# A change to a kernel

A Trainium2 kernel in raw Bass. Each change is traced through the code before it is run; then its result is given, and at the end why.

## The inputs

From the reference program:

~~~python
D_MODEL = 1024
BATCH = 1
SEQ = 256
DEPTH = 2
GRID_W = 64
CTX_LEN = 256
N_EVEN = (DEPTH + 1) // 2
N_ODD = DEPTH // 2
EPS = 1e-6
ROPE_HEAD_DIM = 64
ROPE_FREQS = ROPE_HEAD_DIM // 4
ROPE_BASE = 10000.0
SC_WIDTH = D_MODEL // 2
DA_HEADS = 4
DA_HEAD_DIM = ROPE_HEAD_DIM
DA_V_DIM = 2 * DA_HEAD_DIM
DA_QK_WIDTH = DA_HEADS * 2 * DA_HEAD_DIM
DA_WIDTH = DA_HEADS * DA_V_DIM
Q_BLOCK = 128
EVEN_SPLITS = (SC_WIDTH, 2 * SC_WIDTH, 3 * SC_WIDTH, 3 * SC_WIDTH + DA_QK_WIDTH, 3 * SC_WIDTH + 2 * DA_QK_WIDTH)
EVEN_IN = 3 * SC_WIDTH + 2 * DA_QK_WIDTH + DA_WIDTH
EVEN_OUT = SC_WIDTH + DA_WIDTH
POOL_WINDOWS = (2, 4, 8, 16)
POOL_RADII = tuple(w // 2 for w in POOL_WINDOWS)
POOL_GROUPS = 4
POOL_WIDTH = D_MODEL // 2
POOL_GROUP_DIM = POOL_WIDTH // POOL_GROUPS
RET_HEADS = 4
RET_QK_DIM = ROPE_HEAD_DIM
RET_V_DIM = 2 * RET_QK_DIM
RET_QK_WIDTH = RET_HEADS * RET_QK_DIM
RET_WIDTH = RET_HEADS * RET_V_DIM
RET_CHUNK = 128
ODD_OUT = POOL_WIDTH + RET_WIDTH
TOP_K = 4
def setup_inputs(seed=0):
    out = dict(first_inputs(seed))
    for name, value in second_inputs(seed + 1).items():
        if name != "x":
            out[name + "_2"] = value
    return out
def setup_inputs(seed=0):
    import zlib
    import numpy as np
    out = dict(_drawn_inputs(seed))
    spreads = {}
    factors = {'da_q_norm': 5.52,
     'da_k_norm': 4.811,
     'da_lq1': 7.666,
     'da_lk1': 8.0,
     'da_lq2': 6.449,
     'da_lk2': 8.0,
     'da_subln_g': 2.728,
     'pool_scale': 3.641,
     'ret_gn_g': 6.269,
     'ffn_conv_b': 8.0,
     'g_post_mix_2': 2.937,
     'attn_norm_w_2': 2.945,
     'hgrn_lb_2': 3.703,
     'hgrn_norm_w_2': 6.402,
     'g_post_ffn_2': 4.393,
     'b_router_2': 4.231,
     'b_gu_2': 8.0,
     'b_down_2': 8.0}
    for name, (base, spread) in spreads.items():
        noise = np.random.default_rng([zlib.crc32(name.encode()), seed]).standard_normal(out[name].shape)
        drawn = base * np.exp(spread * noise) if base else spread * noise
        out[name] = __import__('jax').numpy.asarray(drawn.astype(out[name].dtype))
    for name, factor in factors.items():
        out[name] = (out[name] * factor).astype(out[name].dtype)
    return out
~~~

## The kernel

This version passes the check below. Parts that the changes do not touch are left out, as marked.

~~~python
from contextlib import ExitStack
import numpy as np
import concourse.bass as bass
from concourse import mybir
ALU = mybir.AluOpType
ACT = mybir.ActivationFunctionType
AX = mybir.AxisListType
F32 = mybir.dt.float32
I32 = mybir.dt.int32
P = 128
D = 1024
DC = D // P
S = 256
T2 = 512
FFN = 2816
FC = FFN // P
EPS = 1e-6
LAM0 = 0.2
NE = 32
# ... lines 20 to 25 stand in the diff
HC = 32
VEC = [("cin", 16), ("c2", 8), ("mod_b0", 48), ("n1_0", 8), ("n2_0", 8), ("scw", 12), ("qg", 1), ("kg", 1),
       ("lq1", 1), ("lk1", 1), ("lq2", 1), ("lk2", 1), ("subln", 1), ("hlb", 8),
       ("mod_b1", 48), ("mod_b2", 48), ("n1_1", 8), ("n2_1", 8),
       ("pscale", 4), ("decf", 4), ("decb", 4), ("gng", 1),
       ("fcw_0", 66), ("fcw_1", 66), ("fcb_0", 22), ("fcb_1", 22),
       ("gpm", 8), ("gqm", 8), ("anw", 4), ("hnw", 4), ("gpf", 8), ("gqf", 8),
       ("bgu", 512), ("bdn", 256)]
TAB = [("ones", 256), ("eps", 1), ("ident", 128), ("bd64", 128), ("rot", 128), ("cos", 256), ("sin", 256),
       ("tri", 128), ("hmask", 128), ("rbase", 256), ("iota", 2 * CAP), ("bidx", MAXB + 1),
       ("hreset", 256), ("fold4", NE), ("fold", 64)]
LATE = [("lncnt", 512), ("invc", 1024)]
def offsets(spec):
    at, out = 0, {}
    for name, n in spec:
        out[name] = (at, n)
        at += n
    return out, at
VOFF, NV = offsets(VEC)
TOFF, NT = offsets(TAB)
VLATE, TLATE = VOFF["mod_b1"][0], TOFF["tri"][0]
def tables():
# ... lines 48 to 66 left out
    q = np.arange(S)
    d = q[:, None] - q[None]
    cnt = ((d >= 0) & (d <= 128)).astype(np.float32) + ((d >= 0) & (d % 4 == 0)) + ((d >= 0) & (d % 16 == 0))
    cnt = cnt.reshape(2, P, S).transpose(1, 0, 2)
    t["lncnt"] = np.where(cnt > 0, np.log(np.maximum(cnt, 1.0)), -1e30).reshape(P, -1)
    t["rbase"] = q[None] - p[:, None]
    invc = np.stack([1.0 / (np.minimum(q + r + 1, S) - np.maximum(q - r, 0)) for r in (1, 2, 4, 8)])
    t["invc"] = np.broadcast_to(invc.reshape(1, -1), (P, 4 * S))
    t["iota"] = np.broadcast_to(np.arange(2 * CAP) % CAP, (P, 2 * CAP))
    t["bidx"] = np.broadcast_to(np.arange(MAXB + 1), (P, MAXB + 1))
    t["hreset"] = np.broadcast_to((q % HC != 0), (P, S))
    t["eps"] = np.full((P, 1), EPS)
    t["fold4"] = p[:, None] % NE == np.arange(NE)[None]
    t["fold"] = p[:, None] % 64 == np.arange(64)[None]
    return [np.ascontiguousarray(np.concatenate([np.asarray(t[n], np.float32).reshape(P, w) for n, w in spec], axis=1))
            for spec in (TAB, LATE)]
def program(nc, xin, vec, tab, late, brouter, mod_w, ev_w_in, ev_w_out, od_w_in, od_w_out, pool_w,
            ffn_w_up, ffn_w_down, w_ada, w_in2, w_out2, w_router, w_gu, w_down, out):
    with ExitStack() as ctx:
        def sb(name, shape, dt=F32):
# ... lines 87 to 97 stand in the diff
        gsc = sb("gsc", [P, 6, DC, 2])
        cs = sb("cs", [P, DC, 32])
        sel = sb("sel", [P, 64])
        sm = sb("sm", [P, 128])
        brow = sb("brow", [1, NE])
# ... lines 103 to 109 stand in the diff
            return vecs[:, at + a:at + (n if b is None else b)]
        def V1(name, i=0):
            return V(name, i, i + 1)
        def C(name, a=0, b=None):
            at, n = TOFF[name]
            return tabs[:, at + a:at + (n if b is None else b)]
        ident, ones, bd64, rotm = C("ident"), C("ones", 0, P), C("bd64"), C("rot")
        def late_row(i):
            return xT[:, i, S:T2]
        lncnt, invc = [[late_row(i) for i in r] for r in (range(2, 4), range(4, 8))]
        def Qh(h):
            return big[:, h, :]
        def Kh(h):
            return big[:, 4 + h, :]
        def Vt(tt):
            return big[:, 8 + tt, :]
        def Yc(j):
            return big[:, 12 + j, :]
        def Oh(h):
            return big[:, 16 + h, :]
        bank_full = [sem(f"bank_full{i}") for i in range(8)]
        bank_free = [sem(f"bank_free{i}") for i in range(8)]
        w_full = [sem(f"w_full{i}") for i in range(RING)]
        w_used = sem("w_used")
        names = {}
        def G(name):
            if name not in names:
                names[name] = sem(name)
            return names[name]
# ... lines 139 to 142 left out
        places = []
        ring_now = [RING]
        ring_use = [[0, -1] for _ in range(RING)]
        def place():
            i = min(range(ring_now[0]), key=lambda i: ring_use[i][1])
            uses, last = ring_use[i]
            ring_use[i] = [uses + 1, len(places)]
            places.append((i, uses, last))
            return i, uses
        def full(eng, key):
            b, n = turn[key]
            eng.wait_ge(bank_full[b], n + 1)
            return bank[b]
# ... lines 156 to 188 left out
        CAT2 = [half(32 + i) for i in range(8)]
        OA = QA
        OA_ALL = big[:, 0:2, :].rearrange("p a (b s) -> p (a b) s", s=S)
        OR = KA
        Y2 = [half(i) for i in range(8)]
        YF = CAT2
        KDT = [half(40), half(46)]
        AM = [half(41), half(47)]
        ST = [[big[:, 21 + n // 4, P * (n % 4):P * (n % 4) + P] for n in range(8)],
              [hT[:, 4 + n // 2, S + P * (n % 2):S + P * (n % 2) + P] for n in range(8)]]
        def a2_heads(tiles, u):
            qt, hs = A2[u]
            q0 = 64 * (hs[0] % 2)
            return tiles[q0:q0 + 64, hs[0] // 2:hs[0] // 2 + len(hs), P * qt:P * qt + P]
        def a2_turned(c):
            return (0, 1, 2, 3) if c < 2 else (0, 1, 4, 5)
        def a2_stat(u):
            return sm[:, 8 * (u % 4):8 * (u % 4) + 8]
        def DECAY(h):
            return sm[:, 64 + 8 * h:72 + 8 * h]
# ... lines 209 to 215 stand in the diff
        GL = big[:, 6, :]
        LI = big[:, 7, :]
        SI = big[:, 8, :]
        AV = big[:, 9, :]
        AC = big[:, 10, :]
# ... lines 221 to 228 stand in the diff
        posn = big[:, 13, 0:64].rearrange("p (t e) -> p t e", t=2)
        gate = big[:, 13, 64:128].rearrange("p (t e) -> p t e", t=2)
        offt = big[:, 13, 128:128 + MAXB + 1]
        lg = big[:, 13, 192:256].rearrange("p (t e) -> p t e", t=2)
        lr = big[:, 13, 256:320].rearrange("p (t e) -> p t e", t=2)
        msk = big[:, 13, 320:384].rearrange("p (t e) -> p t e", t=2)
        cum = big[:, 13, 384:416]
        rt = big[:, 13, 416:512]
        le = big[:, 14, 0:NE]
        le2 = big[:, 14, NE:2 * NE]
        col = big[:, 14, 2 * NE:2 * NE + 3]
        diag = big[:, 15, 0:2 * (MAXB + 1)]
        LP = GL[:, 0:S]
        pgain = sm[:, 112:120]
        NPAIR = FC
        HSUM = [wring[:, NARROW + i // 2, 1024 * (i % 2):1024 * (i % 2) + 1024].rearrange("p (k s) -> p k s", k=4)
                for i in range(4)]
        WSUM = [wring[:, NARROW + 2 + i, :].rearrange("p (t k n) -> p t k n", t=4, k=4) for i in range(2)]
        PART = [[wring[:, NARROW + 4, 768 * i + S * x:768 * i + S * x + S] for x in range(3)] for i in range(2)]
        COUT = [tmp[:, 4:6, :], big[:, 22:24, :]]
        PRODUCTS = {}
        order = 0
        for i in range(NPAIR + 1):
            for name in (("first", "t4", "t2", "t1", "b21", "t3") if i == 0 else
                         ("first", "b22", "t2", "t1", "b21", "t3", "t4")):
# ... lines 254 to 259 left out
        PAIR_SLOT = {}
        SUMMED = [(0, 5)] + [(1, part) for part in range(5)] + [(2, 1), (2, 2)]
        at_half = [wring[:, NARROW + i // 2, D * (i % 2):D * (i % 2) + D] for i in range(10)]
        MODW = at_half[0:3]
        LATEW, LATE_SUM = [wring[:, 9, 0:D], wring[:, 9, D:], wring[:, 10, 0:D]], [wring[:, 11, 0:D], wring[:, 11, D:]]
        ACC = [at_half[6:8], at_half[3:5], at_half[5:7], at_half[7:8], at_half[8:9], at_half[9:10],
# ... lines 266 to 272 left out
        MOE = {}
# ... lines 274 to 277 left out
        def _(pe):
            pending = [0]
            def mm(o, l, r, start, stop, inc=None):
                ins = pe.matmul(o, l, r, start=start, stop=stop, skip_group_check=True)
                if inc is not None:
                    ins.then_inc(inc, 1)
                elif pending[0]:
# ... lines 285 to 287 left out
            def claim(key, b=None):
                if b is None:
# ... lines 290 to 296 left out
            def slot(src):
                stream.append(src)
                i, uses = place()
                pe.wait_ge(w_full[i], 16 * (uses + 1))
                return wring[:, i, :]
# ... lines 302 to 324 left out
            def modulation(m, part):
                w = (mod_w[0], mod_w[1], w_ada[0])[m].rearrange("(p t) n -> p t n", t=8)
                bk, fl = claim(("mr", m, part), 7)
                for s in range(4):
                    ws = slot((w[:, 2 * s:2 * s + 2, D * part:D * part + D], 2048)).rearrange("p (k n) -> p k n", k=2)
                    for k in range(2):
                        t = 2 * s + k
                        for g in range(4):
                            mm(bk[32 * g:32 * g + 32, 0:256], cs[:, t, :], ws[:, k, 256 * g:256 * g + 256],
                               t == 0, t == 7, fl if t == 7 and g == 3 else None)
                    done()
            def reduce(m, part):
                i = SUMMED.index((m, part))
                ws = ACC[i]
# ... lines 339 to 342 left out
                for x, acc in enumerate(ws):
                    last = x == len(ws) - 1
# ... lines 345 to 348 left out
            def turn_rows(m, part):
                freed(pe, ("mr", m, part))
                bk, fl = claim(("mod", m, part), 6 if m == 0 or (m == 1 and part % 2 == 0) else 7)
                for i in range(2):
                    ins = pe.transpose(bk[:, P * i:P * i + P], rows[:, part % 2, P * i:P * i + P], ident)
                ins.then_inc(fl, 1)
            def project(keys, src, n, T, wait=True, first=0, tok0=0):
                ws = slot(src).rearrange("p (k n) -> p k n", k=8)
                for cc, key in enumerate(keys):
                    bk, fl = claim(key)
                    for k in range(DC):
                        if wait:
                            hwait(n, k)
                        mm(bk[:, 0:T], ws[:, k, P * cc:P * cc + P], hT[:, k, tok0:tok0 + T],
                           k == 0, k == DC - 1, fl if k == DC - 1 else None)
                done()
            def project_rows(tag, w, c0, n, tiles, cols=range(2)):
                for s in cols:
                    ws = slot(colsrc(w, c0 + 256 * s)).rearrange("p (k n) -> p k n", k=8)
                    for tt in tiles:
                        bk, fl = claim((tag, s, tt))
                        for k in range(DC):
                            hwait(n, k)
                            mm(bk[:, 0:256], hT[:, k, P * tt:P * tt + P], ws[:, k, :],
                               k == 0, k == DC - 1, fl if k == DC - 1 else None)
                    done()
            def contract(tag, w, srcs, T, waits, behind=None, between=None):
                ng = (len(srcs) + 7) // 8
                for pair in range(4):
                    b2 = [claim((tag, 2 * pair + cc)) for cc in range(2)]
                    for g in range(ng):
                        k0, k1 = 8 * g, min(8 * g + 8, len(srcs))
                        ws = slot(colsrc(w, 256 * pair, 256, k0, k1)).rearrange("p (k n) -> p k n", n=256)
                        for cc in range(2):
                            for k in range(k0, k1):
# ... lines 384 to 386 left out
                                mm(b2[cc][0][:, 0:T], ws[:, k - k0, P * cc:P * cc + P], srcs[k],
# ... lines 388 to 393 left out
            def ffn_seven(l, T):
# ... lines 395 to 400 left out
                def weights(ws, kh, nh):
                    return [ws[:, 4 * kh + k, P * nh:P * nh + P] for k in range(4)]
# ... lines 403 to 414 left out
                for i in range(NPAIR):
# ... lines 416 to 428 left out
                    product(i, "first", x0, weights(own[i], 0, 0), moving(0, 0), True)
# ... lines 430 to 448 left out
                PAIR_SLOT["down", l] = len(places)
# ... lines 450 to 478 left out
                ring_now[0] = RING
                PAIR_SLOT["back", l] = len(places) - 1
                for i in range(NARROW, RING):
# ... lines 482 to 538 left out
            def fill(u, held):
                ws = held.rearrange("p (k n) -> p k n", k=8)
                if u < 4:
                    bk, fl = claim(("v0", 1, u))
                    for k in range(DC):
                        mm(bk[:, 0:256], hT[:, k, P * u:P * u + P], ws[:, k, :], k == 0, k == DC - 1,
                           fl if k == DC - 1 else None)
                else:
                    part, j = FILL[u]
                    bk, fl = claim(("g", part, j))
                    for k in range(DC):
                        mm(bk[:, :], ws[:, k, P * (j % 2):P * (j % 2) + P], hT[:, k, :], k == 0, k == DC - 1,
                           fl if k == DC - 1 else None)
            for u in range(len(UNITS) + 2):
                if u < len(UNITS):
# ... lines 554 to 556 left out
                    elif u >= 4 and u % 2 == 0:
# ... lines 558 to 569 left out
            PAIR_SLOT["out"] = len(places)
            PAIR_SLOT["free"] = max(ring_use[i][1] for i in range(NARROW, RING)) + 1
# ... lines 572 to 617 left out
            ws = slot((pool_w[0].rearrange("g c d -> c g d"), 512))
            for g in range(4):
                pe.wait_ge(G("pooled"), g + 1)
                bk, fl = claim(("pw", g))
                mm(bk[:, 0:S], ws[:, P * g:P * g + P], RCAT[g], True, True, fl)
# ... lines 623 to 626 left out
            PAIR_SLOT["free_late"] = max(ring_use[i][1] for i in range(NARROW, RING)) + 1
# ... lines 628 to 658 left out
            def a_pv(pair):
# ... lines 660 to 663 left out
                for i in range(len(hs)):
                    for kt in range(qt + 1):
                        for u, (bk, fl) in zip(pair, bks):
                            h = A2[u][1][i]
                            q0 = 64 * (h % 2)
                            at = P * (i * (qt + 1) + kt)
                            last = i == len(hs) - 1 and kt == qt
                            mm(bk[q0:q0 + 64, P * i:P * i + P], VA[kt][:, 64 * h:64 * h + 64],
                               tmp[:, 4 + u % 2, at:at + P], i == 0 and kt == 0, last, fl if last else None)
# ... lines 673 to 733 left out
            contract("wo2", w_out2[0], CAT2, S, lambda k: pe.wait_ge(G("cat2"), k + 1))
            stat("post", ones, [hT[:, c, 0:S] for c in range(DC)], lambda c: freed(pe, ("wo2", c)))
# ... lines 736 to 766 left out
            turn_rows(2, 5)
            pe.wait_ge(G("mask"), 2)
            for tt in range(2):
                bk, fl = claim(("rank", tt))
                mm(bk[:, 0:NE], C("tri"), msk[:, tt, :], True, tt == 0, fl if tt == 0 else None)
                if tt:
                    mm(bk[:, 0:NE], ones, msk[:, 0, :], False, True, fl)
            bk, fl = claim("count")
            for tt in range(2):
                mm(bk[:, 0:NE], ones, msk[:, tt, :], tt == 0, tt == 1, fl if tt else None)
            turn_h2(1)
            pe.wait_ge(G("diag"), 1)
            bk, fl = claim("tab")
            mm(bk[:, 0:2 * (MAXB + 1)], ones, diag, True, True, fl)
            pe.wait_ge(G("gates"), 1)
            bk, fl = claim("gt")
            for tt in range(2):
                for r in range(4):
                    ins = mm(bk[NE * r:NE * r + NE, P * tt:P * tt + P], gate[:, tt, :], ident, tt == 0, tt == 1)
            ins.then_inc(fl, 1)
            base = len(stream)
# ... lines 788 to 796 stand in the diff
                if inc is not None:
                    ins.then_inc(inc, 1)
            def halves(bk, i):
                return bk[CAP * i:CAP * i + CAP, :]
            def kchunk(x, k):
                at = P * (k % 4) + CAP * (k // 4)
                return x[:, at:at + CAP]
            def gather(sels, inc):
                pe.wait_ge(G("m_sel"), sels)
                for tt in range(2):
                    for i in range(2):
                        last = tt == 1 and i == 1
                        xmm(halves(bank[7], i), SEL[:, tt, :], H2[:, tt, T2 * i:T2 * i + T2], tt == 0, tt == 1,
                            G("m_rows") if last else inc if (tt == 0 and i == 0) else None)
            def flip(dst, src, n, inc):
                for c in range(n):
                    ins = pe.transpose(dst[:, P * c:P * c + P], src[:, P * c:P * c + P], ident)
                ins.then_inc(inc, 1)
            def turn_act(hf):
                for c in (2 * hf, 2 * hf + 1):
                    at = 256 * (c // 2) + c % 2
                    ins = pe.transpose(bank[6 + c // 2][:, P * c:P * c + P], AV[:, at:at + 255:2], ident)
                    if c % 2:
                        ins.then_inc(G("m_at"), 1)
            def token_ids(sels, inc):
                pe.wait_ge(G("m_sel"), sels)
                for tt in range(2):
                    xmm(bank[7][0:1, 0:CAP], IDS[:, tt:tt + 1], SEL[:, tt, :], tt == 0, tt == 1,
                        G("m_rows") if tt else inc)
            def bias():
# ... lines 827 to 835 stand in the diff
                            inc = G("m_glu") if q == 1 else G("m_lin")
                        elif t < 7 and q == 3:
                            inc = G("moe_used")
                        elif t == 0 and q == 0:
                            inc = first
                        xmm(halves(bank[4 + q // 2], q % 2), kchunk(XG, t), ws[:, T2 * q:T2 * q + T2], False, t == 7, inc)
            def down(e, n, ss=range(4)):
# ... lines 843 to 849 stand in the diff
                            last = j == 1 and i == 1
                            xmm(halves(bank[6], i), kchunk(AC, k), ws[:, j, T2 * i:T2 * i + T2], k == 0, k == 7,
                                (G("m_y") if s == 3 else G("moe_used")) if last else None)
            def scatter(inc=None, halfway=None):
                for c4 in range(4):
                    if c4 == 2 and halfway:
                        halfway()
                    for i in range(2):
                        c = 4 * i + c4
                        xmm(bank[c // 2][:, S * (c % 2):S * (c % 2) + S],
                            YK[CAP * i:CAP * i + CAP, P * c4:P * c4 + P], SGT[CAP * i:CAP * i + CAP, :],
                            False, False, inc if c == 7 else None)
            for b in range(4, 8):
                pe.wait_ge(bank_free[b], turns[b])
            freed(pe, "bg")
            pe.wait_ge(G("tables"), 2)
            gather(1, None)
            nblk = pe.value_load(itab[0:1, 2, MAXB:MAXB + 1], min_val=NE, max_val=MAXB - 1)
            pe.wait_ge(G("m_rows_out"), 1)
            flip(bank[7], XS, 4, G("m_x"))
# ... lines 870 to 872 left out
            gate_up(range(8), 0)
            gather(2, G("moe_used"))
            freed(pe, "bd")
            freed(pe, "gt")
            accs = [claim(("acc", r), r)[0] for r in range(4)]
            for i in range(2):
                for r in range(4):
                    of = slice(NE * r, NE * r + NE)
                    xmm(accs[r][:, S * i:S * i + S], BD[of, P * i:P * i + P], GT[of, :], i == 0, True)
            pe.wait_ge(G("m_act"), 1)
            turn_act(0)
            pe.wait_ge(G("m_rows_out"), 2)
            flip(bank[7], XS, 4, G("m_x"))
            pe.wait_ge(G("m_xg"), 2)
            turn_act(1)
            pe.wait_ge(G("m_lin_in"), 1)
            pe.wait_ge(G("m_oh"), 2)
            bias()
            down(0, 1, range(2))
            token_ids(3, None)
            down(0, 1, range(2, 4))
# ... lines 894 to 903 stand in the diff
                    pe.wait_ge(G("m_oh"), b + 2)
                    pe.wait_ge(G("m_lin_in"), b + 1)
                pe.wait_ge(G("m_yk"), b)
                scatter(None, banks_read)
                bias()
                pe.wait_ge(G("m_act"), b + 1)
                turn_act(0)
                pe.wait_ge(G("m_tok"), b + 1)
                turn_act(1)
                down(e, b + 1)
            pe.wait_ge(G("m_xg"), nblk + 1)
            pe.wait_ge(G("m_gs"), nblk)
            flip(bank[7], SGS.rearrange("p t s -> p (t s)"), 2, G("m_gt"))
            pe.wait_ge(G("m_sgt"), nblk)
            pe.wait_ge(G("m_yk"), nblk)
            scatter(G("moe_done"))
            pe.wait_ge(G("m_lin_in"), nblk)
            for n, c in enumerate((0, 1, 2, 3, 6, 7, 4, 5)):
                if c < 6:
                    pe.wait_ge(G("fin_sq_act"), c + 1)
# ... lines 924 to 927 left out
        def _(act):
            chain = [0]
            def link(ins):
                chain[0] += 1
                ins.then_inc(G("act_chain"), 1)
                act.wait_ge(G("act_chain"), chain[0])
# ... lines 934 to 967 left out
            def ffn_seven(l, T):
                half = T // 2
                for i in range(NPAIR + 1):
                    if i < NPAIR:
                        act.wait_ge(G(f"st_prod{l}"), PRODUCTS[i, "first"])
# ... lines 973 to 998 left out
            def take_rows(m, part):
# ... lines 1000 to 1003 left out
                release(A(rows[:, part % 2, :], bk[:, 0:256], ACT.Copy), ("mr", m, part))
# ... lines 1005 to 1229 left out
            for c in range(DC):
                bk = full(act, ("wo2", c))
                A(Y2[c], bk[:, 0:S], ACT.Copy, scale=pgain[:, c:c + 1])
                release(A(hT[:, c, 0:S], bk[:, 0:S], ACT.Square), ("wo2", c))
# ... lines 1234 to 1253 left out
            def take_rows_x(n):
                act.wait_ge(G("m_rows"), n)
                A(XS, bank[7][:, :], ACT.Copy).then_inc(G("m_rows_out"), 1)
            def take_columns(n):
                act.wait_ge(G("m_xn"), n - 2)
                act.wait_ge(G("m_lin"), n - 1)
                A(XG, XN, ACT.Copy).then_inc(G("m_xg"), 1)
# ... lines 1261 to 1263 left out
            def take_act(n):
                for hf in range(2):
                    act.wait_ge(G("m_at"), 2 * n + hf - 1)
# ... lines 1267 to 1271 left out
            nblk = act.value_load(itab[0:1, 2, MAXB:MAXB + 1], min_val=NE, max_val=MAXB - 1)
# ... lines 1273 to 1276 left out
            with act.Fori(1, nblk) as b:
# ... lines 1278 to 1290 left out
        def _(dve):
            chain = [0]
            v = dve
            def link(ins):
                chain[0] += 1
                ins.then_inc(G("dve_chain"), 1)
                dve.wait_ge(G("dve_chain"), chain[0])
            def TT(o, a, b, op):
                return v.tensor_tensor(o, a, b, op)
            def TS(o, a, s1, s2, op0, op1=None):
                return v.tensor_scalar(o, a, s1, s2, op0, op1) if op1 is not None else v.tensor_scalar(o, a, s1, None, op0)
# ... lines 1302 to 1333 left out
            def accumulate(m, part, ts=range(8)):
                i = SUMMED.index((m, part))
                for t in ts:
# ... lines 1337 to 1353 left out
            def weight_sums(l, i):
                at, uses, last = places[PAIR_SLOT[l, i]]
                ws = wring[:, at, :].rearrange("p (k n) -> p k n", k=8)
                b11, b12, b21, b22 = ws[:, 0:4, 0:P], ws[:, 0:4, P:], ws[:, 4:8, 0:P], ws[:, 4:8, P:]
                t1, t2, t3, t4 = (WSUM[i % 2][:, t] for t in range(4))
                dve.wait_ge(w_full[at], 16 * (uses + 1))
# ... lines 1360 to 1502 left out
            def conv_gates(part, j):
# ... lines 1504 to 1513 left out
                elif part == 0:
# ... lines 1515 to 1638 left out
            def hgrn_states(h):
# ... lines 1640 to 1643 left out
                for tt in range(2):
                    ins = v.copy_predicated(am[:, P * tt:P * tt + P], C("hmask").bitcast(I32), bk[:, P * tt:P * tt + P])
# ... lines 1646 to 1697 left out
            for tt in range(2):
# ... lines 1699 to 1705 left out
                link(TS(msk[:, tt, :], C("iota", 0, NE), idxf[:, 0:1], None, ALU.is_equal))
                for i in range(1, 4):
                    ins = STT(msk[:, tt, :], C("iota", 0, NE), idxf[:, i:i + 1], msk[:, tt, :], ALU.is_equal, ADD)
# ... lines 1709 to 1720 left out
            bk = full(dve, "count")
            link(TS(nb, bk[:, 0:NE], float(CAP), 1.0, ALU.is_gt, ADD))
            for i in range(2, 4):
                ins = STT(nb, bk[:, 0:NE], float(CAP * i), nb, ALU.is_gt, ADD)
                if i == 2:
                    link(ins)
            release(ins, "count")
            freed(dve, "count")
# ... lines 1729 to 1733 left out
            link(v.tensor_reduce(col[:, 1:2], le2, AX.X, ALU.max))
            TS(col[:, 0:1], col[:, 0:1], float(NE - 1), None, ALU.min)
            link(TS(col[:, 2:3], col[:, 1:2], minus_p, -float(CAP), ADD, MUL))
            TS(diag[:, 0:MAXB + 1], C("ident", 0, MAXB + 1), col[:, 0:1], None, MUL)
            link(TS(diag[:, MAXB + 1:], C("ident", 0, MAXB + 1), col[:, 2:3], None, MUL))
            TS(sm[:, 126:127], sm[:, 32:33], 1.0, None, MUL).then_inc(G("diag"), 1)
            for tt in range(2):
                TS(IDS[:, tt:tt + 1], minus_p, -1.0, float(P * tt), MUL, ADD)
            TS(itab[:, 1, 0:NE], cum, -1.0, None, ADD)
            link(v.tensor_copy(itab[:, 2, MAXB:MAXB + 1], cum[:, NE - 1:NE]))
            TS(sm[:, 123:124], sm[:, 32:33], 1.0, None, MUL).then_inc(G("tables"), 1)
            for tt in range(2):
                dve.wait_ge(G("gate_exp"), tt + 1)
                link(v.tensor_tensor_reduce(out=gate[:, tt, :], in0=rt[:, 32 * tt:32 * tt + 32], in1=msk[:, tt, :],
                                            scale=1.0, scalar=0.0, op0=MUL, op1=ADD,
                                            accum_out=sm[:, 106 + tt:107 + tt]))
                link(v.reciprocal(sm[:, 108 + tt:109 + tt], sm[:, 106 + tt:107 + tt]))
                link(TS(gate[:, tt, :], gate[:, tt, :], sm[:, 108 + tt:109 + tt], None, MUL))
            TS(sm[:, 125:126], sm[:, 32:33], 1.0, None, MUL).then_inc(G("gates"), 1)
            bk = full(dve, "tab")
# ... lines 1754 to 1759 stand in the diff
                    ins = TS(SEL[:, tt, :], C("iota", 0, CAP), offt[:, bass.ds(b, 1)], posn[:, tt, bass.ds(e, 1)], ADD,
                             ALU.is_equal)
                ins.then_inc(G("m_sel"), 1)
            def one_hot(e):
                one = C("fold").rearrange("p (l e) -> p l e", l=2)[:, :, bass.ds(e, 1)]
                v.tensor_copy(OH, one.to_broadcast([P, 2, CAP])).then_inc(G("m_oh"), 1)
            def gselect(e, b, n):
                for tt in range(2):
                    ins = TS(SGS[:, tt, :], C("iota"), offt[:, bass.ds(b, 1)], posn[:, tt, bass.ds(e, 1)], ADD,
                             ALU.is_equal)
                ins.then_inc(G("m_gs_raw"), 1)
                dve.wait_ge(G("m_gs_raw"), n)
                for tt in range(2):
                    ins = TS(SGS[:, tt, :], SGS[:, tt, :], gate[:, tt, bass.ds(e, 1)], None, MUL)
                ins.then_inc(G("m_gs"), 1)
            def take_x(n):
                dve.wait_ge(G("m_x"), n)
                v.tensor_copy(XG, bank[7][:, :]).then_inc(G("m_xg"), 1)
            def activate(n, e):
                dve.wait_ge(G("m_glu"), n)
                TS(GL, bank[4][:, :], 7.0, None, ALU.min).then_inc(G("m_glu_in"), 1)
                one_hot(e)
                dve.wait_ge(G("m_lin"), n)
                TS(LI, bank[5][:, :], 7.0, -7.0, ALU.min, ALU.max).then_inc(G("m_lin_in"), 1)
                dve.wait_ge(G("m_glu_in"), n)
                dve.wait_ge(G("m_lin_in"), n)
                STT(LI, LI, 1.0, GL, ADD, MUL).then_inc(G("m_prod"), 1)
                dve.wait_ge(G("m_prod"), n)
                dve.wait_ge(G("m_sig"), n)
                TT(AV, LI, SI, MUL).then_inc(G("m_act"), 1)
            def take_ids(n, held):
                dve.wait_ge(G("m_rows"), n + 1)
                if held is not None:
                    dve.wait_ge(G("m_xn"), held)
                v.tensor_copy(ITOK[0:1, :], bank[7][0:1, 0:CAP]).then_inc(G("m_tok"), 1)
# ... lines 1795 to 1800 stand in the diff
            select(0, 0)
            e1 = dve.value_load(itab[0:1, 0, 1:2], min_val=0, max_val=NE - 1)
            dve.wait_ge(G("m_rows"), 1)
            select(e1, 1)
            take_x(1)
            activate(1, e1)
            e2 = dve.value_load(itab[0:1, 0, 2:3], min_val=0, max_val=NE - 1)
            dve.wait_ge(G("m_rows"), 2)
            select(e2, 2)
# ... lines 1810 to 1815 stand in the diff
                take_y(b)
                gselect(ep, b - 1, b)
                dve.wait_ge(G("m_rows"), b + 2)
                select(es, b + 2)
                activate(b + 1, en)
                take_ids(b + 2, b)
            fgain = sm[:, 112:120]
            TT(fgain, V("gqf"), modv[:, 2, 40:48, 0], MUL)
            el = dve.value_load(itab[0:1, 0, bass.ds(nblk - 1, 1)], min_val=0, max_val=NE - 1)
            gselect(el, nblk - 1, nblk)
            take_y(nblk)
            dve.wait_ge(G("moe_done"), 1)
            link(v.tensor_copy(big[:, 19, :], bank[3][:, :]))
            y = big[:, 19, :].rearrange("p (c s) -> p c s", s=S)
            TT(hT[:, 6:8, 0:S], y, y, MUL).then_inc(G("fin_sq_dve"), 1)
            dve.wait_ge(G("fin_rstd"), 1)
            for c in range(DC):
                ins = STT(YF[c], bank[c // 2][:, S * (c % 2):S * (c % 2) + S], fgain[:, c:c + 1], tmp[:, 0, 0:S], MUL, MUL)
                if c < DC - 1:
                    ins.then_inc(G("y_final"), 1)
# ... lines 1836 to 1839 left out
        def _(pool):
            source = hT.rearrange("p (i c) t -> p i c t", i=2)
            target = XN.rearrange("p (c i s) -> p i c s", c=4, i=2)
            pool.wait_ge(G("tables"), 2)
            nblk = pool.value_load(itab[0:1, 2, MAXB:MAXB + 1], min_val=NE, max_val=MAXB - 1)
            with pool.Fori(1, nblk) as b:
                pool.wait_ge(G("m_tok"), b)
                pool.wait_ge(G("m_xg"), b + 1)
                pool.tensor_tensor(PACE, IDS[0:1, 0:1], IDS[0:1, 1:2], ALU.add)
                for g in range(CAP // 16):
                    _, toks = nc.values_load_multi_w_load_instructions(
                        ITOK[0:1, 16 * g:16 * g + 16], engines=[pool.engine], min_val=0, max_val=S - 1,
                        skip_runtime_bounds_check_because="each is 0 or the number of one token, below S")
                    for i, t in enumerate(toks):
                        s = 16 * g + i
                        ins = pool.tensor_copy(target[:, :, :, s:s + 1], source[:, :, :, bass.ds(t, 1)])
                ins.then_inc(G("m_xn"), 1)
            for c in range(DC - 1):
                pool.wait_ge(G("y_final"), c + 1)
                pool.tensor_tensor(xT[:, c, 0:S], xT[:, c, 0:S], YF[c], ALU.add).then_inc(G("x_final"), 1)
        @block.sync
        def _(sp):
            sp.dma_start(xT[:, :, :], xin).then_inc(G("x_loaded"), 16)
            n0 = MOE["slot0"]
            def load(n, src, w):
                i = places[n][0]
                sp.dma_start(wring[:, i, 0:w] if len(src.shape) == 2 else
                             wring[:, i, 0:w].rearrange("p (k n) -> p k n", k=src.shape[1]),
                             src).then_inc(w_full[i], 16)
            def wait_free(n):
                i, uses, last = places[n]
                if last >= 0:
                    sp.wait_ge(w_used, min(last + 1, n))
                if last == PAIR_SLOT["back", 0]:
                    for part in range(5):
                        full(sp, ("mr", 1, part))
                if last == PAIR_SLOT["back", 1]:
                    full(sp, ("mr", 2, 1))
                    full(sp, ("mr", 2, 2))
            def load_mod(n):
                m, part = SUMMED[n // 8]
                t = n % 8
                if n == 0:
                    sp.wait_ge(w_used, PAIR_SLOT["free"])
                if n == 8:
                    sp.wait_ge(G("st_prod0"), PRODUCTS[NPAIR - 1, "b22"])
                    sp.wait_ge(G("st_out0"), NPAIR)
                if n == 48:
                    sp.wait_ge(G("st_prod1"), PRODUCTS[NPAIR - 1, "b22"])
                    sp.wait_ge(G("st_out1"), NPAIR)
                if n >= 3:
                    sp.wait_ge(G("mod_acc"), summed[n - 2])
                w = (mod_w[0], mod_w[1], w_ada[0])[m].rearrange("(p t) n -> p t n", t=8)
                sp.dma_start(mod_tile(n), w[:, t, D * part:D * part + D]).then_inc(G(f"modw_in{n % 3}"), 16)
            at = PAIR_SLOT["down", 0] + NARROW - 1
            beside = {PAIR_SLOT["out"] + NARROW - 1: range(0, 8), at: range(8, 16), at + 1: range(16, 28),
                      at + 2: range(28, 38), at + 3: range(38, 48), PAIR_SLOT["down", 1] + NARROW - 1: range(48, 56),
                      PAIR_SLOT["down", 1] + NARROW: range(56, 64)}
            for n, (src, w) in enumerate(stream):
                wait_free(n)
                load(n, src, w)
                for k in beside.get(n, ()):
                    load_mod(k)
            def expert(s, e):
                if s < GUC:
                    return w_gu[0, e, P * s:P * s + P, :]
                return w_down[0, e, 256 * (s - GUC):256 * (s - GUC) + 256, :].rearrange("(p j) n -> p j n", p=P)
# ... lines 1907 to 1921 stand in the diff
            sp.wait_ge(G("stored"), 16 * DC)
def columns(a):
    return np.asarray(a).reshape(-1, P).T
def kernel(**inputs):
    import concourse.bacc as _bacc
    from concourse.bass_utils import run_bass_kernel_spmd as _run
    i = {k: np.asarray(a) for k, a in inputs.items()}
    packed = {
        "cin": np.stack([i["c"][0].reshape(P, 8), i["c_ctx"].reshape(P, 8)], axis=2).reshape(P, 16),
        "c2": i["c_2"][0].reshape(P, 8),
        "mod_b0": columns(i["mod_b"][0]), "mod_b1": columns(i["mod_b"][1]), "mod_b2": columns(i["b_ada_2"][0]),
        "n1_0": columns(i["norm1_g"][0]), "n2_0": columns(i["norm2_g"][0]),
        "n1_1": columns(i["norm1_g"][1]), "n2_1": columns(i["norm2_g"][1]),
        "scw": columns(i["sc_conv_w"][0]),
        "qg": np.tile(i["da_q_norm"][0], 2)[:, None], "kg": np.tile(i["da_k_norm"][0], 2)[:, None],
        "lq1": np.tile(i["da_lq1"][0], 2)[:, None], "lk1": np.tile(i["da_lk1"][0], 2)[:, None],
        "lq2": np.tile(i["da_lq2"][0], 2)[:, None], "lk2": np.tile(i["da_lk2"][0], 2)[:, None],
        "subln": columns(i["da_subln_g"][0]), "pscale": columns(i["pool_scale"][0]),
        "decf": np.tile(i["ret_decay_f"], (P, 1)), "decb": np.tile(i["ret_decay_b"], (P, 1)),
        "gng": columns(i["ret_gn_g"][0]),
# ... lines 1942 to 1964 left out
~~~

## The check

Each version is built for the chip and then run in the instruction-level simulator with its race detector on. The run must end, and the outputs must be finite and agree with the reference within bounds. A version can fail by a data race, a semaphore race, a deadlock, NaN or inf, wrong values, a read of memory that it has not written, or a refusal by the build. The simulator fills memory that was never written with NaN and refuses most reads of bytes that still belong to an earlier tile.

## Change 1, to the kernel above

~~~diff
--- before.py
+++ after.py
@@ -20,6 +20,7 @@
 CAP = 64
 MAXB = S * 4 // CAP + NE
 RING = 12
+STAGED = 4
 NARROW = 7
 SLOT = 2048
 GUC = 8
@@ -87,11 +88,13 @@
             return ctx.enter_context(nc.sbuf_tensor(name, shape, dt))
         def sem(name):
             return ctx.enter_context(nc.semaphore(name))
-        wring = sb("wring", [P, RING, SLOT])
+        arena = sb("arena", [P, RING * SLOT + 30 * T2])
+        wring = arena[:, 0:RING * SLOT].rearrange("p (r n) -> p r n", n=SLOT)
         xT = sb("xT", [P, DC, T2])
         hT = sb("hT", [P, DC, T2])
-        big = sb("big", [P, 24, T2])
-        tmp = sb("tmp", [P, 6, T2])
+        big_at, tmp_at = RING * SLOT, RING * SLOT + 24 * T2
+        big = arena[:, big_at:tmp_at].rearrange("p (r n) -> p r n", n=T2)
+        tmp = arena[:, tmp_at:tmp_at + 6 * T2].rearrange("p (r n) -> p r n", n=T2)
         vecs = sb("vecs", [P, NV])
         tabs = sb("tabs", [P, NT])
         modv = sb("modv", [P, 3, 48, 2])
@@ -103,7 +106,7 @@
         rows = sb("rows", [P, 2, 256])
         topi = sb("topi", [P, 8], mybir.dt.uint32)
         wr = sb("wr", [P, DC, NE])
-        itab = rows.rearrange("p a b -> p (a b)")[:, 0:3 * (MAXB + 1)].bitcast(I32).rearrange("p (r b) -> p r b", r=3)
+        itab = rows.rearrange("p a b -> p (a b)")[:, 0:4 * (MAXB + 1)].bitcast(I32).rearrange("p (r b) -> p r b", r=4)
         bank = [ctx.enter_context(nc.psum_tensor(f"bank{i}", [P, 512], F32)) for i in range(8)]
         def V(name, a=0, b=None):
             at, n = VOFF[name]
@@ -209,7 +212,7 @@
         H2 = big[:, 0:4, :].rearrange("p a b -> p (a b)").rearrange("p (t d) -> p t d", t=2)
         XS = big[:, 4, :]
         XG = big[:, 5, :]
-        XN = big[:, 20, :]
+        XN = big[:, 4, :]
         IDS = big[:, 14, 2 * NE + 4:2 * NE + 6]
         PACE = big[0:1, 14, 2 * NE + 6:2 * NE + 7]
         ITOK = rows.rearrange("p a b -> p (a b)")[:, 512 - CAP:512].bitcast(I32)
@@ -221,8 +224,11 @@
         YK = big[:, 11, :]
         SGT = big[:, 12, 0:S]
         SEL = big[:, 12, S:S + 2 * CAP].rearrange("p (t s) -> p t s", t=2)
-        SGS = big[:, 23, 0:4 * CAP].rearrange("p (t s) -> p t s", t=2)
-        OH = big[:, 23, 4 * CAP:6 * CAP].rearrange("p (l s) -> p l s", l=2)
+        SGS = big[:, 15, 0:4 * CAP].rearrange("p (t s) -> p t s", t=2)
+        OH = big[:, 15, 4 * CAP:6 * CAP].rearrange("p (l s) -> p l s", l=2)
+        STAGE_AT = [big_at + 16 * T2, big_at + 20 * T2, big_at, tmp_at + 2 * T2]
+        STAGE = [arena[:, at:at + SLOT] for at in STAGE_AT]
+        stage_full = [sem(f"stage_full{j}") for j in range(STAGED)]
         BG = tmp[:, 1, :]
         BD = tmp[:, 2, 0:S]
         GT = tmp[:, 4, 0:S]
@@ -788,9 +794,12 @@
             MOE["slot0"] = base
             for s in range(RING):
                 place()
-            def wslot(s, e):
+            def wslot(s, e, b):
                 i, uses, last = places[base + s]
-                pe.wait_ge(w_full[i], e * 16 + 16 * (uses + 1))
+                if s < STAGED and b is not None:
+                    pe.wait_ge(G("m_staged"), b * STAGED + (s + 1 - STAGED))
+                else:
+                    pe.wait_ge(w_full[i], e * 16 + 16 * (uses + 1))
                 return wring[:, i, :]
             def xmm(o, l, r, start, stop, inc=None):
                 ins = pe.matmul(o, l, r, start=start, stop=stop, skip_group_check=True)
@@ -827,9 +836,9 @@
                 for hf, i in ((0, 0), (1, 1), (0, 1), (1, 0)):
                     rows_of = slice(64 * hf, 64 * hf + 64)
                     xmm(halves(bank[4 + hf], i), OH[rows_of, i, :], BG[rows_of, :], True, False)
-            def gate_up(ts, e, first=None):
+            def gate_up(ts, e, b=None, first=None):
                 for t in ts:
-                    ws = wslot(t, e)
+                    ws = wslot(t, e, b)
                     for q in range(4):
                         inc = None
                         if t == 7 and q % 2:
@@ -843,7 +852,7 @@
                 for s in ss:
                     if s < 2:
                         pe.wait_ge(G("m_ac"), 2 * n + s - 1)
-                    ws = wslot(GUC + s, e).rearrange("p (j n) -> p j n", j=2)
+                    ws = wslot(GUC + s, e, None).rearrange("p (j n) -> p j n", j=2)
                     for j in range(2):
                         k = 2 * s + j
                         for i in range(2):
@@ -894,10 +903,10 @@
             with pe.Fori(1, nblk) as b:
                 e = pe.value_load(itab[0:1, 0, bass.ds(b, 1)], min_val=0, max_val=NE - 1)
                 pe.wait_ge(G("m_xg"), b + 1)
-                gate_up(range(2), e, G("moe_used"))
+                gate_up(range(6), e, b, G("moe_used"))
                 pe.wait_ge(G("m_gs"), b)
                 flip(bank[7], SGS.rearrange("p t s -> p (t s)"), 2, G("m_gt"))
-                gate_up(range(2, 8), e)
+                gate_up(range(6, 8), e, b)
                 pe.wait_ge(G("m_sgt"), b)
                 token_ids(b + 3, G("moe_used"))
                 def banks_read():
@@ -1754,6 +1763,8 @@
             v.tensor_copy(itab[:, 0, :], bk[:, 0:MAXB + 1])
             release(v.tensor_copy(offt, bk[:, MAXB + 1:2 * (MAXB + 1)]), "tab")
             freed(dve, "tab")
+            link(TS(itab[:, 2, 0:MAXB], offt[:, 0:MAXB], 0.0, None, ALU.is_equal))
+            link(TS(itab[:, 3, :], itab[:, 0, :], 1, None, ALU.max))
             TS(sm[:, 124:125], sm[:, 32:33], 1.0, None, MUL).then_inc(G("tables"), 1)
             def select(e, b):
                 for tt in range(2):
@@ -1795,6 +1806,12 @@
             def take_y(n):
                 dve.wait_ge(G("m_y"), n)
                 v.tensor_copy(YK, bank[6][:, :]).then_inc(G("m_yk"), 1)
+            def stage(count, fresh):
+                for j in range(STAGED):
+                    i = places[MOE["slot0"] + j][0]
+                    dve.wait_ge(stage_full[j], count * 16)
+                    v.tensor_copy(wring[:, i, :], arena[:, bass.ds(fresh * (STAGE_AT[j] - SLOT * i) + SLOT * i, SLOT)]
+                                  ).then_inc(G("m_staged"), 1)
             dve.wait_ge(G("tables"), 2)
             nblk = dve.value_load(itab[0:1, 2, MAXB:MAXB + 1], min_val=NE, max_val=MAXB - 1)
             one_hot(0)
@@ -1810,6 +1827,9 @@
             take_x(2)
             take_ids(2, None)
             with dve.Fori(1, nblk) as b:
+                eb = dve.value_load(itab[0:1, 3, bass.ds(b, 1)], min_val=1, max_val=NE - 1)
+                fresh = dve.value_load(itab[0:1, 2, bass.ds(b, 1)], min_val=0, max_val=1)
+                stage(eb, fresh)
                 ep = dve.value_load(itab[0:1, 0, bass.ds(b - 1, 1)], min_val=0, max_val=NE - 1)
                 en = dve.value_load(itab[0:1, 0, bass.ds(b + 1, 1)], min_val=0, max_val=NE - 1)
                 es = dve.value_load(itab[0:1, 0, bass.ds(b + 2, 1)], min_val=0, max_val=NE - 1)
@@ -1907,15 +1927,37 @@
             for s in range(RING):
                 wait_free(n0 + s)
                 load(n0 + s, expert(s, 0), SLOT)
+            def source(s, e):
+                if s < GUC:
+                    return w_gu[0, bass.ds(e, 1), P * s:P * s + P, :].rearrange("a p n -> p (a n)")
+                return w_down[0, bass.ds(e, 1), 256 * (s - GUC):256 * (s - GUC) + 256, :].rearrange(
+                    "a (p j) n -> p j (a n)", p=P)
+            def load_stage(j, src):
+                sp.dma_start(STAGE[j], src).then_inc(stage_full[j], 16)
+            full(sp, ("wo2", 7))
+            load_stage(0, expert(0, 1))
+            load_stage(1, expert(1, 1))
             sp.wait_ge(G("tables"), 1)
-            with sp.Fori(1, NE) as e:
+            c = sp.value_load(itab[0:1, 1, 0:1], min_val=0, max_val=MAXB - 2)
+            for s in range(STAGED, GUC):
+                sp.wait_ge(G("moe_used"), c * RING + (s + 1))
+                load(n0 + s, expert(s, 1), SLOT)
+            sp.wait_ge(G("m_rows"), 2)
+            load_stage(2, expert(2, 1))
+            sp.wait_ge(G("m_at"), 1)
+            load_stage(3, expert(3, 1))
+            for s in range(GUC, RING):
+                sp.wait_ge(G("moe_used"), c * RING + (s + 1))
+                load(n0 + s, expert(s, 1), SLOT)
+            with sp.Fori(2, NE) as e:
+                past = sp.value_load(itab[0:1, 1, bass.ds(e - 2, 1)], min_val=0, max_val=MAXB - 2)
                 c = sp.value_load(itab[0:1, 1, bass.ds(e - 1, 1)], min_val=0, max_val=MAXB - 2)
-                for s in range(RING):
+                for s in range(STAGED):
+                    sp.wait_ge(G("m_staged"), past * STAGED + (s + 1))
+                    load_stage(s, source(s, e))
+                for s in range(STAGED, RING):
                     sp.wait_ge(G("moe_used"), c * RING + (s + 1))
-                    src = (w_gu[0, bass.ds(e, 1), P * s:P * s + P, :].rearrange("a p n -> p (a n)") if s < GUC else
-                           w_down[0, bass.ds(e, 1), 256 * (s - GUC):256 * (s - GUC) + 256, :].rearrange(
-                               "a (p j) n -> p j (a n)", p=P))
-                    load(n0 + s, src, SLOT)
+                    load(n0 + s, source(s, e), SLOT)
             for c in range(DC):
                 sp.wait_ge(G("x_final") if c < DC - 1 else G("x_last"), c + 1 if c < DC - 1 else 1)
                 sp.dma_start(out[P * c:P * c + P, :], xT[:, c, 0:S]).then_inc(G("stored"), 16)
~~~

### Trace

1. The hunks, in order.
 - `STAGED = 4` is added.
 - `wring`, `big` and `tmp` become views of one `arena`.
 - `itab` grows from 3 to 4 rows of 49.
 - `XN` moves from big row 20 to row 4, the row of `XS`.
 - `SGS` and `OH` move from row 23 to row 15. `STAGE_AT` names big rows 16-19, 20-23, 0-3 and tmp rows 2-5, and four `stage_full` semaphores are added.
 - `wslot` waits on `m_staged` for s < 4 when `b` is given.
 - `gate_up` and `down` pass the new arguments. The loop's split of `gate_up` moves from 2/6 to 6/2.
 - DVE writes itab rows 2 and 3.
 - `stage` is defined and called at the top of the DVE loop with `eb` and `fresh`.
 - SP loads expert 1 statically, part of it into the stages, then runs experts 2 to 31 in a loop.

2. Space and bounds. The arena holds 12*2048 + 30*512 = 39936 fp32 per partition, the same sum as the three tensors it replaces. The last stage starts at tmp_at + 1024 and ends at tmp_at + 3072, exactly the arena's end. In `stage` the start is SLOT*i or STAGE_AT[j], both inside the arena. `fresh` is bounded 0 to 1. No partition is reached through a later dim: each view keeps dim 0 as the row.

3. `itab`. MAXB = 256*4/64 + 32 = 48, so four rows take 196 words of `rows`. Row 1 of `rows`, transposed by `turn_rows(2, 5)`, starts at 256, and `ITOK` starts at 448. Writing `itab[:, 2, 0:MAXB]` leaves word 48, the block count, alone. `itab[:, 3, :]` reads `itab[:, 0, :]`, written by a DVE copy. Could that read be stale? The `freed(dve, "tab")` in between waits on the later `offt` copy, and the row-2 `link` stands between as well. The immediate is a Python `1` on int32 data. Vector immediates are fp32, and values below 2^24 are exact. How the builder encodes a Python integer is not shown.

4. Meaning of `fresh`. `col[:, 2:3]` is (start - p) * -64, so `offt[b]` = 64*(b - start). It is zero on an expert's first block, a negative zero included. Each column of `diag` has one nonzero entry, so the ones-matmul gives it exactly.

5. Moved buffers. `XN` on row 4: Pool in trip b waits `m_xg >= b + 1`. For b = 1 that is 2, reached by `take_x(2)` after the second flip of `XS`, so both reads of `XS` are over. Row 15: `diag` occupies columns 0-97 and is read by the "tab" matmul. DVE passed `full(dve, "tab")` before it first writes `OH` or `SGS`.

6. Stage areas. Rows 16-19 hold `CAT2` (`half` itself is not printed; two halves per row is consistent with `Y2` and row 19's final use), read by `contract("wo2", ...)`. SP waits `full(sp, ("wo2", 7))`, the last of those matmuls. Matmuls complete in program order. Rows 20-23 held `KDT`, `AM` and `ST[0]`, whose printed role is in the earlier HGRN part. Rows 0-3 are `H2`, last read by `gather(2)`; SP waits `m_rows >= 2`, its closing increment. tmp rows 2 and 4 are `BD` and `GT`, read by the accumulator seeds. `turn_act(0)` follows on PE and gives `m_at` = 1. At the end `YF` and big row 19 are written by DVE after its own copies, and expert 31's stage has then been consumed. Uses in the left-out lines cannot be checked.

7. DVE write against PE reads of slots 0-3. Before trip b's `stage`, DVE has run `activate(b)`, which waits `m_lin >= b`: block b-1, t = 7, q = 3. All gate matmuls of block b-1 are then done, so overwriting is ordered. When `fresh` is 0 the copy maps the slot onto itself with equal source and destination. In a 2-port mode each half reads and writes its own elements, so nothing is shifted.

8. Counts on `m_staged`. Each trip adds 4. PE in block 1 waits 1, 2, 3, 4; in block 10 it waits 37 to 40, and trip 10 brings 36 to 40. SP for expert e waits `past*4 + s + 1`, where past is the last block of e-2. Block past+1 is the first of e-1, which stages to exactly that value. Non-fresh copies never read the stage, so the reload is safe. `stage_full[j]` is 16k after expert k, matching `eb*16`, and the next DMA is issued only after that copy, so two loads never share an open wait.

9. Counts on `moe_used`. Block 0 gives 7 from t = 0..6, 1 from `gather(2, ...)`, and 3 from `down`: 11. Block 1's first matmul makes 12, then t = 0 gives 13. The 6/2 split moves only the flip: still seven increments from t < 7, then `token_ids`, then three. For slot s the wait `c*12 + s + 1` still names block c's use.

10. Does the prologue progress with expert 0 in one block, c = 0? SP needs 5 to 8 for slots 4-7, all reached in block 0 by `gather(2)`. Then `m_rows` 2 and `m_at` 1 come with no dependence on SP. Stages 2 and 3 load. Slot 8 needs 9, slot 10 needs 11, both from `down(0, 1)`. Slot 11 needs 12, given by block 1's first matmul, which needs only stage 0's copy. DVE's `stage` and PE's loop proceed.

11. Does it progress with c = 1, expert 0 in two blocks? SP waits `moe_used >= 1*12 + 5 = 17` for slot 4 before `load_stage(2, ...)`. DVE in trip 1 has `eb = max(0, 1) = 1` and waits `stage_full[2] >= 16`. PE passes t = 0 and 1 (count 14) and waits `m_staged >= 3` at t = 2. That is a cycle: SP on PE, PE on DVE, DVE on SP. It exists only when expert 0 receives more than 64 of the 256 tokens.

12. How likely is that? There are 1024 assignments over 32 experts, a mean of 32. Expert 0 would need over twice the mean. The router bias is scaled by 4.231 but its base is not printed, and tokens may be correlated. The printed lines do not settle it; it is a minority case.

13. Steady state. For expert e-1, SP's slot 11 waits on block c+1's first matmul, which needs stage e-1, loaded earlier in the same trip. The last trip e = 31 waits on blocks that exist, since `nb` is at least 1. PE's `m_gs >= b` comes after t = 5; `gselect` follows `take_y(b)`, whose `m_y` is from the preceding `down`. No cycle appears.

14. Weighing. The riskiest access is DVE overwriting ring slots 0-3, closed by `dve.wait_ge(G("m_lin"), n)` in `activate`. The one real weakness is the step 11 deadlock, dependent on data: expert 0 above 64 tokens. Smaller doubts are the integer immediate and unseen users of rows 20-23. The forecast is a pass, with a hang as the main alternative.

Verdict before the run: it passes the check (chance of passing: 70 in 100).

### Result

The version passed the check. It also gave the right result on a Trainium2 chip.

## Why change 1 passed

A near version failed with a semaphore race:

~~~text
SemaphoreRace: PE (I-4461) waits for semaphore $129 stage_full0 >= 16, which can be met by SP (I-9960) (incremented it to 16) and also by SP (I-9984) (incremented it to 32): on hardware the wait may pass after either.
~~~

From that version to this one:

~~~diff
--- before.py
+++ after.py
@@ -107,5 +107,5 @@
         topi = sb("topi", [P, 8], mybir.dt.uint32)
         wr = sb("wr", [P, DC, NE])
-        itab = rows.rearrange("p a b -> p (a b)")[:, 0:3 * (MAXB + 1)].bitcast(I32).rearrange("p (r b) -> p r b", r=3)
+        itab = rows.rearrange("p a b -> p (a b)")[:, 0:4 * (MAXB + 1)].bitcast(I32).rearrange("p (r b) -> p r b", r=4)
         bank = [ctx.enter_context(nc.psum_tensor(f"bank{i}", [P, 512], F32)) for i in range(8)]
         def V(name, a=0, b=None):
@@ -797,10 +797,8 @@
             def wslot(s, e, b):
                 i, uses, last = places[base + s]
-                if s >= STAGED:
+                if s < STAGED and b is not None:
+                    pe.wait_ge(G("m_staged"), b * STAGED + (s + 1 - STAGED))
+                else:
                     pe.wait_ge(w_full[i], e * 16 + 16 * (uses + 1))
-                elif b is None:
-                    pe.wait_ge(stage_full[s], 16)
-                else:
-                    pe.wait_ge(G("m_staged"), b * STAGED + (s + 1 - STAGED))
                 return wring[:, i, :]
             def xmm(o, l, r, start, stop, inc=None):
@@ -1767,4 +1765,5 @@
             freed(dve, "tab")
             link(TS(itab[:, 2, 0:MAXB], offt[:, 0:MAXB], 0.0, None, ALU.is_equal))
+            link(TS(itab[:, 3, :], itab[:, 0, :], 1, None, ALU.max))
             TS(sm[:, 124:125], sm[:, 32:33], 1.0, None, MUL).then_inc(G("tables"), 1)
             def select(e, b):
@@ -1808,8 +1807,8 @@
                 dve.wait_ge(G("m_y"), n)
                 v.tensor_copy(YK, bank[6][:, :]).then_inc(G("m_yk"), 1)
-            def stage(e, fresh):
+            def stage(count, fresh):
                 for j in range(STAGED):
                     i = places[MOE["slot0"] + j][0]
-                    dve.wait_ge(stage_full[j], e * 16 + 16)
+                    dve.wait_ge(stage_full[j], count * 16)
                     v.tensor_copy(wring[:, i, :], arena[:, bass.ds(fresh * (STAGE_AT[j] - SLOT * i) + SLOT * i, SLOT)]
                                   ).then_inc(G("m_staged"), 1)
@@ -1829,5 +1828,5 @@
             take_ids(2, None)
             with dve.Fori(1, nblk) as b:
-                eb = dve.value_load(itab[0:1, 0, bass.ds(b, 1)], min_val=0, max_val=NE - 1)
+                eb = dve.value_load(itab[0:1, 3, bass.ds(b, 1)], min_val=1, max_val=NE - 1)
                 fresh = dve.value_load(itab[0:1, 2, bass.ds(b, 1)], min_val=0, max_val=1)
                 stage(eb, fresh)
@@ -1883,9 +1882,9 @@
             sp.dma_start(xT[:, :, :], xin).then_inc(G("x_loaded"), 16)
             n0 = MOE["slot0"]
-            def load(n, src, w, landed=None):
+            def load(n, src, w):
                 i = places[n][0]
                 sp.dma_start(wring[:, i, 0:w] if len(src.shape) == 2 else
                              wring[:, i, 0:w].rearrange("p (k n) -> p k n", k=src.shape[1]),
-                             src).then_inc(landed or w_full[i], 16)
+                             src).then_inc(w_full[i], 16)
             def wait_free(n):
                 i, uses, last = places[n]
@@ -1928,5 +1927,5 @@
             for s in range(RING):
                 wait_free(n0 + s)
-                load(n0 + s, expert(s, 0), SLOT, stage_full[s] if s < STAGED else None)
+                load(n0 + s, expert(s, 0), SLOT)
             def source(s, e):
                 if s < GUC:
~~~

The easiest place to break is how PE learns that expert 0's first four weight slots have landed. SP issues `load_stage(0, expert(0, 1))` after `full(sp, ("wo2", 7))`, with no wait on PE having passed its expert 0 waits.

The near version counted both loads on `stage_full[0]`, and PE waited for 16 there. Its message says that wait can be met by the increment to 16 or the one to 32. Likely I-9960 is expert 0's load and I-9984 is expert 1's stage load. An increment that a wait did not count races with it only when it is ordered neither after the wait nor after the increments that the wait counted; here nothing gave the second load either order. The Trainium skill's DMA page adds that two DMAs in flight on one semaphore can fill a count before the first has landed.

This version loads expert 0 with `.then_inc(w_full[i], 16)`. `wslot` takes the `m_staged` branch only for `s < STAGED and b is not None`, so block 0 waits on `w_full`. No later load touches `w_full` of slots 0 to 3.

`stage_full[j]` then counts experts from 1, and DVE waits `count * 16`. From expert 2 on, SP first waits `past * STAGED + (s + 1)` on `m_staged`, which the first block of expert e-1 supplies, so each reload follows the copy that waited on its predecessor.

The trace in hindsight. The forecast was right. Step 8 decided it: `m_staged` orders each stage reload. No step says that expert 0's slots 0 to 3 are counted on `w_full` apart from `stage_full`, which is what the near version lacked.

Step 13 is false in "which needs stage e-1": in trip e, block c+1 is the first of expert e and needs stage e, loaded in that trip.

Step 11 recounts correctly: 11, then 12, 13, 14, with SP at 17, DVE at `stage_full[2]` and PE at `m_staged` 3. This version has that cycle whenever expert 0 takes more than 64 tokens (not run). The passes show only that the tested inputs avoid it.

The build accepted the integer immediate, but the pass does not test that it lifts 0 to 1: with expert 0 in one block, every block from 1 on has an expert of at least 1, so a `max` with 1 changes nothing that DVE loads. Step 6 rested on left-out lines for rows 16 to 23; the simulator reported no race there.

To carry over. When a load is moved to a staging buffer with its own semaphore, check that each increment that a wait on that semaphore does not count is ordered after that wait or after the increments that the wait counts. Then rerun the prologue with the first expert spanning two blocks, because a clamped count can wait for a load that is itself held back.
